# Second FFN: the Winograd weight sums of the down projection move from the vector engine to GpSimd

A Trainium2 kernel in raw Bass, reviewed for correctness before it was run.

## The reference

~~~python
import math
import jax, jax.numpy as jnp
from jax import lax
import numpy as np
D_MODEL = 1024
BATCH = 1
SEQ = 1024
DEPTH = 2
GRID_W = 64
CTX_LEN = 256
N_MIXERS = 2
MIXER_MLA = 0
MIXER_CONV = 1
N_HEADS = 8
QK_NOPE = 128
QK_ROPE = 64
V_HEAD = 128
Q_LORA = 256
KV_LORA = 128
CONV_W = 3
D_FF = ((8 * D_MODEL + 3 * 256 - 1) // (3 * 256)) * 256
ROPE_THETA = 10000.0
NORM_EPS = 1e-6
Q_BLOCK = 128
ATTN_SCALE = 1.0 / math.sqrt(QK_NOPE + QK_ROPE)
N_MLA_LAYERS = (DEPTH + N_MIXERS - 1) // N_MIXERS
N_CONV_LAYERS = DEPTH // N_MIXERS
kernel_name = "hybrid_mla_shortconv_dit_block"
def rmsnorm(x, w):
    xf = x.astype(jnp.float32)
    y = xf * lax.rsqrt(jnp.mean(xf * xf, axis=-1, keepdims=True) + NORM_EPS)
    return (y * w.astype(jnp.float32)).astype(x.dtype)
def modulate(h, shift, scale):
    return h * (1 + scale) + shift
def axial_angles(n_tok):
    rows = n_tok // GRID_W
    row, col = jnp.meshgrid(jnp.arange(rows), jnp.arange(GRID_W), indexing="ij")
    row = row.reshape(-1).astype(jnp.float32)
    col = col.reshape(-1).astype(jnp.float32)
    n_freq = QK_ROPE // 4
    freqs = ROPE_THETA ** (-jnp.arange(n_freq, dtype=jnp.float32) / n_freq)
    return row[:, None] * freqs, col[:, None] * freqs
def rotate_half(x, ang):
    x1, x2 = jnp.split(x, 2, axis=-1)
    cos, sin = jnp.cos(ang), jnp.sin(ang)
    return jnp.concatenate([x1 * cos - x2 * sin, x2 * cos + x1 * sin], axis=-1)
def axial_rope(x, ang_row, ang_col):
    extra = x.ndim - 3
    shp = (ang_row.shape[0],) + (1,) * extra + (ang_row.shape[1],)
    xr, xc = jnp.split(x.astype(jnp.float32), 2, axis=-1)
    out = jnp.concatenate([rotate_half(xr, ang_row.reshape(shp)),
                           rotate_half(xc, ang_col.reshape(shp))], axis=-1)
    return out.astype(x.dtype)
def mla_qkv(h, w_dq, q_norm, w_uq, w_dkv, kv_norm, w_ukv):
    b, n, _ = h.shape
    q = (rmsnorm(h @ w_dq, q_norm) @ w_uq).reshape(b, n, N_HEADS, QK_NOPE + QK_ROPE)
    kv_a = h @ w_dkv
    kv = (rmsnorm(kv_a[..., :KV_LORA], kv_norm) @ w_ukv).reshape(b, n, N_HEADS, QK_NOPE + V_HEAD)
    return (q[..., :QK_NOPE], q[..., QK_NOPE:],
            kv[..., :QK_NOPE], kv_a[..., KV_LORA:], kv[..., QK_NOPE:])
def attend(q_nope, q_rope, k_nope, k_rope, v):
    s = (jnp.einsum("bqhd,bkhd->bhqk", q_nope, k_nope)
         + jnp.einsum("bqhr,bkr->bhqk", q_rope, k_rope))
    p = jax.nn.softmax(s.astype(jnp.float32) * ATTN_SCALE, axis=-1).astype(v.dtype)
    return jnp.einsum("bhqk,bkhd->bqhd", p, v)
def mla_mixer(h_lat, h_ctx, w_dq, q_norm, w_uq, w_dkv, kv_norm, w_ukv, w_o,
              ang_row, ang_col, with_ctx_out):
    b, n, _ = h_lat.shape
    qn_l, qr_l, kn_l, kr_l, v_l = mla_qkv(h_lat, w_dq, q_norm, w_uq, w_dkv, kv_norm, w_ukv)
    qr_l = axial_rope(qr_l, ang_row, ang_col)
    kr_l = axial_rope(kr_l, ang_row, ang_col)
    qn_c, qr_c, kn_c, kr_c, v_c = mla_qkv(h_ctx, w_dq, q_norm, w_uq, w_dkv, kv_norm, w_ukv)
    k_nope = jnp.concatenate([kn_c, kn_l], axis=1)
    k_rope = jnp.concatenate([kr_c, kr_l], axis=1)
    v = jnp.concatenate([v_c, v_l], axis=1)
    nb = n // Q_BLOCK
    def to_blocks(t):
        return jnp.moveaxis(t.reshape(b, nb, Q_BLOCK, *t.shape[2:]), 1, 0)
    o = lax.map(lambda q: attend(q[0], q[1], k_nope, k_rope, v), (to_blocks(qn_l), to_blocks(qr_l)))
    o = jnp.moveaxis(o, 0, 1).reshape(b, n, N_HEADS * V_HEAD)
    y_lat = o @ w_o
    y_ctx = None
    if with_ctx_out:
        o_c = attend(qn_c, qr_c, kn_c, kr_c, v_c)
        y_ctx = o_c.reshape(b, h_ctx.shape[1], N_HEADS * V_HEAD) @ w_o
    return y_lat, y_ctx
def short_conv(h, w_in, w_conv, w_out):
    b_g, c_g, xv = jnp.split(h @ w_in, 3, axis=-1)
    u = lax.conv_general_dilated(c_g * xv, w_conv[:, None, :], window_strides=(1,),
                                 padding=[(CONV_W // 2, CONV_W // 2)],
                                 dimension_numbers=("NWC", "WIO", "NWC"),
                                 feature_group_count=D_MODEL)
    return (b_g * u) @ w_out
def swiglu(h, w_gate, w_up, w_down):
    return (jax.nn.silu(h @ w_gate) * (h @ w_up)) @ w_down
def setup_inputs(seed: int = 0) -> dict:
    key = jax.random.key(seed)
    ks = jax.random.split(key, 24)
    f32 = jnp.float32
    def nrm(k, shape, scale):
        return jax.random.normal(k, shape, f32) * scale
    def gain(k, shape):
        return 1.0 + 0.02 * jax.random.normal(k, shape, f32)
    d = D_MODEL
    return {
        "x": nrm(ks[0], (BATCH, SEQ, d), 1.0),
        "c": nrm(ks[1], (BATCH, d), 1.0),
        "ctx": nrm(ks[2], (BATCH, CTX_LEN, d), 1.0),
        "c_ctx": nrm(ks[3], (d,), 1.0),
        "ada_w": nrm(ks[4], (DEPTH, d, 6 * d), 0.5 * d ** -0.5),
        "ada_b": nrm(ks[5], (DEPTH, 6 * d), 0.02),
        "norm_mix": gain(ks[6], (DEPTH, d)),
        "norm_ffn": gain(ks[7], (DEPTH, d)),
        "mla_w_dq": nrm(ks[8], (N_MLA_LAYERS, d, Q_LORA), d ** -0.5),
        "mla_q_norm": gain(ks[9], (N_MLA_LAYERS, Q_LORA)),
        "mla_w_uq": nrm(ks[10], (N_MLA_LAYERS, Q_LORA, N_HEADS * (QK_NOPE + QK_ROPE)), Q_LORA ** -0.5),
        "mla_w_dkv": nrm(ks[11], (N_MLA_LAYERS, d, KV_LORA + QK_ROPE), d ** -0.5),
        "mla_kv_norm": gain(ks[12], (N_MLA_LAYERS, KV_LORA)),
        "mla_w_ukv": nrm(ks[13], (N_MLA_LAYERS, KV_LORA, N_HEADS * (QK_NOPE + V_HEAD)), KV_LORA ** -0.5),
        "mla_w_o": nrm(ks[14], (N_MLA_LAYERS, N_HEADS * V_HEAD, d), (N_HEADS * V_HEAD) ** -0.5),
        "conv_w_in": nrm(ks[15], (N_CONV_LAYERS, d, 3 * d), d ** -0.5),
        "conv_w": nrm(ks[16], (N_CONV_LAYERS, CONV_W, d), CONV_W ** -0.5),
        "conv_w_out": nrm(ks[17], (N_CONV_LAYERS, d, d), d ** -0.5),
        "ffn_w_gate": nrm(ks[18], (DEPTH, d, D_FF), d ** -0.5),
        "ffn_w_up": nrm(ks[19], (DEPTH, d, D_FF), d ** -0.5),
        "ffn_w_down": nrm(ks[20], (DEPTH, D_FF, d), D_FF ** -0.5),
        "final_norm": gain(ks[21], (d,)),
    }
def reference(x, c, ctx, c_ctx, ada_w, ada_b, norm_mix, norm_ffn,
              mla_w_dq, mla_q_norm, mla_w_uq, mla_w_dkv, mla_kv_norm, mla_w_ukv, mla_w_o,
              conv_w_in, conv_w, conv_w_out, ffn_w_gate, ffn_w_up, ffn_w_down, final_norm):
    d = D_MODEL
    ang_row, ang_col = axial_angles(x.shape[1])
    silu_c = jax.nn.silu(c)
    silu_cc = jax.nn.silu(c_ctx)
    for i in range(DEPTH):
        mixer = i % N_MIXERS
        j = i // N_MIXERS
        ctx_live = any(k % N_MIXERS == MIXER_MLA for k in range(i + 1, DEPTH))
        sh1, sc1, g1, sh2, sc2, g2 = jnp.split((silu_c @ ada_w[i] + ada_b[i])[:, None, :], 6, axis=-1)
        n_ctx_mod = 6 if ctx_live else (2 if mixer == MIXER_MLA else 0)
        mc = None
        if n_ctx_mod:
            mc = jnp.split(silu_cc @ ada_w[i][:, :n_ctx_mod * d] + ada_b[i][:n_ctx_mod * d], n_ctx_mod)
        h = modulate(rmsnorm(x, norm_mix[i]), sh1, sc1)
        if mixer == MIXER_MLA:
            h_c = modulate(rmsnorm(ctx, norm_mix[i]), mc[0], mc[1])
            y, y_c = mla_mixer(h, h_c, mla_w_dq[j], mla_q_norm[j], mla_w_uq[j], mla_w_dkv[j],
                               mla_kv_norm[j], mla_w_ukv[j], mla_w_o[j], ang_row, ang_col, ctx_live)
        else:
            y = short_conv(h, conv_w_in[j], conv_w[j], conv_w_out[j])
            y_c = None
            if ctx_live:
                h_c = modulate(rmsnorm(ctx, norm_mix[i]), mc[0], mc[1])
                y_c = short_conv(h_c, conv_w_in[j], conv_w[j], conv_w_out[j])
        x = x + g1 * y
        x = x + g2 * swiglu(modulate(rmsnorm(x, norm_ffn[i]), sh2, sc2),
                            ffn_w_gate[i], ffn_w_up[i], ffn_w_down[i])
        if ctx_live:
            ctx = ctx + mc[2] * y_c
            ctx = ctx + mc[5] * swiglu(modulate(rmsnorm(ctx, norm_ffn[i]), mc[3], mc[4]),
                                       ffn_w_gate[i], ffn_w_up[i], ffn_w_down[i])
    return rmsnorm(x, final_norm)
_drawn_inputs = setup_inputs
def setup_inputs(seed=0):
    import zlib
    import numpy as np
    out = dict(_drawn_inputs(seed))
    spreads = {}
    factors = {'ctx': 6.91,
     'norm_mix': 4.946,
     'norm_ffn': 6.331,
     'mla_q_norm': 8.0,
     'mla_kv_norm': 8.0,
     'final_norm': 2.752}
    for name, (base, spread) in spreads.items():
        noise = np.random.default_rng([zlib.crc32(name.encode()), seed]).standard_normal(out[name].shape)
        drawn = base * np.exp(spread * noise) if base else spread * noise
        out[name] = __import__('jax').numpy.asarray(drawn.astype(out[name].dtype))
    for name, factor in factors.items():
        out[name] = (out[name] * factor).astype(out[name].dtype)
    return out
~~~

## The kernel before

This version passed the check below.

Parts that the change does not touch are left out, as marked.

~~~python
from collections import defaultdict
from contextlib import ExitStack
import numpy as np
import concourse.bass as bass
from concourse import mybir
F32 = mybir.dt.float32
F32R = mybir.dt.float32r
ALU = mybir.AluOpType
ACT = mybir.ActivationFunctionType
AX_X = mybir.AxisListType.X
P = 128
D = 1024
T = 1024
TC = 256
TK = T + TC
KD = D // P
HT = 512
HEADS = 8
NOPE, ROPE, VH = 128, 64, 128
QL, KVL = 256, 128
QK = QL // P
FF = 2816
FFN_BLOCKS = FF // (2 * P)
CONV_BLOCKS = D // (2 * P)
EPS = 1e-6
SCALE = float(1.0 / np.sqrt(NOPE + ROPE))
KT = TK // P
HW = 2 * P + P + 2 * P
SHIFT1, SCALE1, GATE1, SHIFT2, SCALE2, GATE2 = range(6)
N_PE_MOD = 2 * KD
N_ATT_MOD = 4 * KD
PRO_TILES = 4
W_KV, W_KR, W_Q0, W_Q1 = range(PRO_TILES)
MASK16 = [(p + 16) % 32 for p in range(32)]
COND = 32
SEL_BANK = (4, 5)
# ... lines 37 to 55 left out
RING_KINDS = ("T", "OH", "B", "W", "R", "Q")
SPLIT_KINDS = {"T", "W", "Q"}
QUERY_STAGE = (("W", 0), ("R", 0), ("R", 1), ("Q", 0), ("Q", 1))
FOLLOW_AT = {4: ("W", 0), 6: ("Q", 0), 8: ("Q", 1)}
NORM_AT = {4: 0, 8: 1, 12: 2}
MOD_AT = {5: 0, 7: 1}
MOD_LAST = {1: (2, 0), 3: (2, 1), 5: (3, 0), 7: (3, 1)}
PARTS_AT = {6: (0,), 7: (1,), 8: (2,), 9: (3,), 0: (4,), 1: (5, 6), 2: (7,), 3: (8,), 4: (9, 10), 5: (11,)}
EXP_AT = {9: 0, 2: 1, 4: 2, 6: 3}
EARLY_PARTS = 4
# ... lines 66 to 111 left out
PRE_ITEMS = [("HW", -3, 0), ("UV", -3, 0), ("W", -3, 0), ("R", -3, 0), ("Q", -3, 0)]
FIRST_ITEMS = ([item for n in range(9) for item in
# ... lines 114 to 120 left out
QUERY_B_SUM, QUERY_B_ROWS = ("S", 0, 2), ("S", 0, 3)
QUERY_B_DIAG, QUERY_B_LAST = ("M", 0, 0), ("M", 0, 1)
TOK_ORDER = (2, 0, 1)
# ... lines 124 to 127 left out
J_XA, J_CTX, J_XB, J_QA, J_KVC, J_KVA, J_KVB, J_QB, J_MIX = range(9)
# ... lines 129 to 140 left out
AFTER = [(mod_col(0, SHIFT2), 2), (mod_col(1, SHIFT1), 3), (mod_col(1, SHIFT2), 4)]
GATES = [mod_col(0, GATE1), mod_col(0, GATE2), mod_col(1, GATE1), mod_col(1, GATE2)]
A, B = 0, 1
# ... lines 144 to 147 left out
CONV_AT = PRO_TILES + 8 + 6 * FFN_BLOCKS
# ... lines 149 to 172 left out
GATE, UP = 0, 1
WINO = FFN_BLOCKS - 1
KH = KD // 2
PRODUCTS = ((GATE, "A11"), (GATE, "A12"), (UP, "A11"), (UP, "A12"), (GATE, "S2"), (GATE, "S3"), (UP, "S2"),
            (UP, "S3"), (GATE, "S1"), (UP, "S1"), (GATE, "A22"), (UP, "A22"), (GATE, "S4"), (UP, "S4"))
PRODUCTS_END = ((GATE, "A11"), (GATE, "A12"), (UP, "A11"), (UP, "A12"), (GATE, "S2"), (GATE, "S3"), (UP, "S2"),
                (UP, "S3"), (GATE, "A22"), (UP, "A22"), (GATE, "S1"), (UP, "S1"), (GATE, "S4"), (UP, "S4"))
WINO_B = {"A11": "B11", "A12": "B21", "S4": "B22", "A22": "T4", "S1": "T1", "S2": "T2", "S3": "T3"}
SUMS = ("S3", "S1", "S2", "S4")
N_PROD = len(PRODUCTS)
READS = (("C11", GATE), ("C11", UP), ("U2", GATE), ("U3", GATE), ("U2", UP), ("U3", UP), ("U5", GATE), ("C22", GATE),
         ("U5", UP), ("C22", UP), ("C21", GATE), ("C21", UP), ("C12", GATE), ("C12", UP))
READS_END = (("C11", GATE), ("C11", UP), ("U2", GATE), ("U3", GATE), ("U2", UP), ("U3", UP), ("C21", GATE),
             ("C21", UP), ("U5", GATE), ("C22", GATE), ("U5", UP), ("C22", UP), ("C12", GATE), ("C12", UP))
READ_OF = {"C11": "A12", "U2": "S2", "U3": "S3", "C22": "S1", "U5": "S1", "C21": "A22", "C12": "S4"}
LAST_READ = {"A12": "C11", "S2": "U2", "S3": "U3", "S1": "C22", "A22": "C21", "S4": "C12"}
CORNERS = ("C11", "C22", "C21", "C12")
CORNERS_END = ("C11", "C21", "C22", "C12")
CORNER_F = {"C11": 0, "C12": 0, "C21": 1, "C22": 1}
CORNER_HALF = {"C11": 0, "C12": 1, "C21": 0, "C22": 1}
# ... lines 193 to 216 left out
TILES = tile_stream()
TILE_N = {key: n for n, (key, _, _) in enumerate(TILES)}
TILE_SLOT = {key: slot for key, _, slot in TILES}
# ... lines 220 to 222 left out
PJ_CONV = PJ_F0 + 8
PJ_F1 = PJ_CONV + 12 * CONV_BLOCKS
GL_F0 = 16
GL_CONV = GL_F0 + 4 * FFN_BLOCKS
GL_F1 = GL_CONV + 4 * CONV_BLOCKS
DOWN = 2
DUO_FIRST = tuple((mat, name) for mat in (GATE, UP) for name in ("A11", "A12")) \
    + tuple((mat, name) for name in ("S2", "S3", "S1", "S4", "A22") for mat in (GATE, UP))
DUO = ((GATE, "A11"), (UP, "A11"), (DOWN, "P1"), (GATE, "A12"), (UP, "A12"), (DOWN, "P6"), (GATE, "S2"), (UP, "S2"),
       (DOWN, "P7"), (GATE, "S3"), (UP, "S3"), (DOWN, "P4"), (GATE, "S1"), (UP, "S1"), (DOWN, "P2"), (GATE, "S4"),
       (UP, "S4"), (DOWN, "P5"), (GATE, "A22"), (UP, "A22"), (DOWN, "P3"))
DUO_LAST = ((GATE, "A11"), (UP, "A11"), (DOWN, "P1"), (GATE, "A12"), (UP, "A12"), (DOWN, "P6"), (GATE, "S2"),
            (DOWN, "P7"), (UP, "S2"), (DOWN, "P4"), (GATE, "S3"), (DOWN, "P2"), (UP, "S3"), (DOWN, "P5"), (GATE, "A22"),
            (DOWN, "P3"), (UP, "A22"), (GATE, "S1"), (UP, "S1"), (GATE, "S4"), (UP, "S4"))
DUO_END = WINO - 1
DUO_RING = [(n, key) for n in range(WINO) for key in (DUO_FIRST if n == 0 else DUO_LAST if n == DUO_END else DUO)]
DUO_AT = {at: N_PROD * WINO + n for n, at in enumerate(DUO_RING)}
DUO_PROD = {at: N_PROD * WINO + n + 1 for n, at in enumerate(at for at in DUO_RING if at[1][0] != DOWN)}
DOWNS = ("P1", "P6", "P7", "P4", "P2", "P5", "P3")
DOWN_B = {"P1": "C11", "P6": "T2", "P7": "T3", "P4": "T4", "P2": "C21", "P5": "C12", "P3": "C22"}
DOWN_X = {"P1": (0, A), "P6": (0, B), "P7": (4, B), "P4": (4, A), "P2": (0, A), "P5": (4, B), "P3": (0, B)}
CHAIN = ("A11", "S2", "S3", "A22")
FAR = ("P1", "P6", "P4", "P5")
NEAR = ("P7", "P2", "P3")
KEPT = ("A11", "S2", "S3")
DUO_CORNERS, DUO_CORNERS_END = ("C11", "C22", "C12", "C21"), ("C11", "C21", "C22", "C12")
READ_AT = {"C11": "A12", "C22": "S1", "C12": "S4", "C21": "A22"}
TOPS = ("C11", "C22", "T3", "C12", "T2", "C21", "T4")
LOWS = ("C11", "T2", "T3", "C21", "T4", "C12", "C22")
T_SUMS = ("T3", "C12", "T2", "T4")
KEPT_F0, CORNER_IN_F0, PAIR_TOP_F0 = 2 * WINO, 14 * WINO, 4 * WINO
W_SUMS = ("P5", "P6", "P7", "P3")
# ... lines 255 to 266 left out
def t_sum_n(n, what):
    return 4 * n + T_SUMS.index(what) + 1
def w_sum_n(n, name):
    return 4 * (n - 1) + W_SUMS.index(name) + 1
def far_n(n, name, m):
    return 16 * (n - 1) + 4 * FAR.index(name) + m
UNITS = ((A, 0), (A, 1), (B, 0), (B, 1))
PAIR_A = [(f, k) for k in range(KD - 2) for f in range(2)] + [(f, k) for f in range(2) for k in range(KD - 2, KD)]
PAIR_B = [(0, 0), (0, 1), (0, 2), (1, 0)] + [(f, k - 2 * f) for k in range(3, KD) for f in (1, 0)] + [(1, KD - 2), (1, KD - 1)]
CONV_E = (("c", A, 0), ("x", A, 0), ("b", A, 0), ("c", A, 1), ("x", A, 1), ("b", A, 1),
          ("c", B, 0), ("x", B, 0), ("c", B, 1), ("x", B, 1), ("b", B, 0), ("b", B, 1))
E_AT = {key: n for n, key in enumerate(CONV_E)}
CS_AT = {key: n for n, key in enumerate(key for key in CONV_E if key[0] != "x")}
ZM_AT = {key: n for n, key in enumerate(key for key in CONV_E if key[0] == "x")}
N_F0_MOD = 6 * KD
ROWS_OF = {s: range(6 * s - 6, 6 * s) for s in range(1, WINO - 1)}
CONV_FIRST = (("c", 0), ("x", 0), ("b", 0), ("c", 1), ("x", 1), ("b", 1))
CONV_SLOT = {("c", 0): 0, ("x", 0): 1, ("b", 0): 6, ("c", 1): 2, ("x", 1): 3, ("b", 1): 7}
PASSES = HEADS // 2 - 1
QT = HT // 2
QUARTER = (slice(HT, HT + QT), slice(HT + QT, T))
PART = (slice(0, QT), slice(QT, HT))
def near_xe(n, name, m):
    return 8 * (D_F1 + 2) + 12 * (n - 1) + 4 * NEAR.index(name) + m + 1
D_END = down_at(2 * WINO - 1) + 2
# ... lines 292 to 299 left out
RING_FIRST = len(ring_items(PRE_ITEMS + FIRST_ITEMS))
RING_PASS = len(ring_items([item for gb in range(4) for item in group_script(gb, False)]))
RING_LAST = len(ring_items([item for gb in range(4) for item in group_script(gb, True)]))
LAST_QUERY = RING_FIRST + PASSES * RING_PASS - 1
RING_ALL = RING_FIRST + PASSES * RING_PASS + RING_LAST + 1
PREP = {(1, 1): ("wo", 0), (1, 3): ("wo", 1), (1, 4): ("o", 0, A), (1, 6): ("o", 1, A),
        (1, 8): ("o", 2, A), (1, 9): ("o", 3, A), (2, 1): ("wo", 2), (2, 6): ("wo", 3), (3, 3): ("o", 0, B), (3, 4): ("o", 1, B), (3, 5): ("o", 2, B), (3, 6): ("o", 3, B)}
PREP_LOW = {((2, 7) if what == ("wo", 3) else at): what for at, what in PREP.items()}
def build(nc, x_t, ctx_t, cc, c_row, ada_pe, ada_rows, vec, consts, rope, head_w, stream, out_t):
# ... lines 309 to 432 left out
    def slabs(t, at):
        return t[:, at:at + 2, :].rearrange("p s (q n) -> p (s q) n", n=HT)
    def duo_src(n, mat, name):
        if name in ("S2", "P7"):
            return op_full[:, DUO_AT[n, (mat, name)] % 4, :]
# ... lines 438 to 462 left out
    ps = ctx.enter_context(nc.psum_tensor("ps", [P, 8, 512], F32))
    flat = ps[:].rearrange("p b n -> p (b n)")
    def sem(name):
        return ctx.enter_context(nc.semaphore("s_" + name))
# ... lines 467 to 503 left out
    dn_q, xe_q = sem("dn_q"), sem("xe_q")
    down_p, pair_low, pair_sum, w_sum = (sem(n) for n in "down_p pair_low pair_sum w_sum".split())
    kept, corner_in, pair_top = part_1, part_in, corner_top
    far_set, far_in = sem("far_set"), [sem(f"far_in{k}") for k in range(4)]
    def ring_free(eng, at):
        was = at - 4 - N_PROD * WINO
        if was < 0:
            eng.wait_ge(prod, at - 3)
            return
        n, key = DUO_RING[was]
        if key[0] == DOWN:
            eng.wait_ge(down_p, down_pd(n, key[1]))
        else:
# ... lines 517 to 531 left out
    HALF = (slice(0, HT), slice(HT, T))
    ALL = slice(None)
# ... lines 534 to 549 left out
    SOURCES = {"a": (x0[0], x0_hi[0], x0_lo[0], HT, 0), "ctx": (ctx_sb, ctx_hi, ctx_lo, TC, KD),
# ... lines 551 to 585 left out
    def _(sp):
        C = Counts()
# ... lines 588 to 685 left out
        def down_in(s):
            at = f0_at if s < WINO else f1_at
            sp.wait_ge(dn, 8 * (down_at(s) + 2))
            for f in range(2):
                sp.dma_start(w_lo_f[:, 4 + f, :], stream[at(6 * (s % WINO + 1) + 4 + f)]).then_inc(in_dn[f], 16)
        def quads_first(s):
            for f in range(2):
                for mat in (GATE, UP):
                    quad_in(s, mat, f)
        def wino_in(s):
# ... lines 696 to 701 left out
            for mat in (GATE, UP):
                sp.wait_ge(op_l, product_n(s, mat, "A22") + 1)
                quad_in(s + 1, mat, 1)
            for n in rows[4:5]:
                modf_in(n)
            sp.wait_ge(op_l, product_n(s, GATE, "S4") + 1)
            quad_in(s + 1, GATE, 0)
            for n in rows[5:]:
                modf_in(n)
            down_in(s)
            sp.wait_ge(op_l, product_n(s, UP, "S4") + 1)
            quad_in(s + 1, UP, 0)
            for n in ROWS_OF.get(s + 1, ())[:1]:
                modf_in(n)
        def down_raw_in(n):
            at, dst = f1_at(6 * (n + 1) + 4), w_lo_f if n == DUO_END else w_hi_f
            for f in range(2):
                sp.dma_start(dst[:, 4 + f, :], stream[at + f]).then_inc(in_dn[f], 16)
        def duo_in(n):
            s = WINO + n
            if n == DUO_END:
                sp.wait_ge(down_p, down_pd(n, "P2"))
                down_raw_in(n)
                return
            for mat in (GATE, UP):
                sp.wait_ge(op_l, DUO_AT[n, (mat, "S4")] + 1)
                quad_in(s + 1, mat, 0)
            sp.wait_ge(op_l, DUO_AT[n, (GATE, "A22")] + 1)
            quad_in(s + 1, GATE, 1)
            if n == 0:
                sp.wait_ge(dn, 8 * (D_F1 + 2))
                down_raw_in(n)
            sp.wait_ge(op_l, DUO_AT[n, (UP, "A22")] + 1)
            quad_in(s + 1, UP, 1)
            if n > 0:
                sp.wait_ge(op_l, DUO_AT[n, (DOWN, "P3")] + 1)
                down_raw_in(n)
        stream_in(12, 14)
# ... lines 740 to 744 left out
        for free, names in (("S2", (("c", 0), ("x", 0))), ("S3", (("b", 0), ("b", 1))), ("A22", (("c", 1), ("x", 1)))):
            sp.wait_ge(prod, product_n(WINO - 1, UP, free) + 1)
            for key in names:
                n = CONV_FIRST.index(key)
                sp.dma_start(w_lo_f[:, CONV_SLOT[key], :], stream[conv_in_at(3 * key[1] + "cxb".index(key[0]))])\
                    .then_inc(in_cv[n], 16)
        sp.wait_ge(op_l, product_n(WINO - 1, GATE, "S4") + 1)
        stream_in(14, len(TILES))
        sp.wait_ge(t_lo, len(TILES))
# ... lines 754 to 768 left out
    def _(pe):
        C = Counts()
# ... lines 771 to 1114 left out
        def one_product(s, mat, name, job=None):
            n = product_n(s, mat, name)
            pe.wait_ge(op_l, n + 1)
            if at_first(s) and name in ("S2", "S3", "S1", "A22"):
                pe.wait_ge(b_l, 4 * (s // WINO) + ("S2", "S3", "S1", "A22").index(name) + 1)
# ... lines 1120 to 1262 left out
        def duo_product(n, mat, name, job=None):
            at = DUO_AT[n, (mat, name)]
            pe.wait_ge(op_l, at + 1)
            if mat == DOWN:
                what = DOWN_B[name]
                pe.wait_ge(pair_low, low_n(n - 1, what))
                for m in range(4):
                    down_read(pe, n, name, m)
                    mm3(ps[:, 4 + m, :], (op_hi, op_lo), (ALL, at % 4, slice(m * P, (m + 1) * P)),
                        pair_op[home(n - 1, what)], ALL, True, True, name not in ("P1", "P2", "P5")).then_inc(down_p, 1)
                return
            bank_read_duo(n, mat, name)
# ... lines 1275 to 1283 left out
        def down_end_duo():
            for at, corner in enumerate(("C11", "C21")):
                pe.wait_ge(pair_low, low_n(DUO_END, corner))
                for m in range(4):
                    if at == 0:
                        pe.wait_ge(xe, near_xe(DUO_END, "P3", m))
                    last = mm3(ps[:, 4 + m, :], (w_hi, w_lo), (ALL, 4 + at, slice(m * P, (m + 1) * P)),
                               pair_op[home(DUO_END, corner)], ALL, at == 0, at == 1)
# ... lines 1292 to 1383 left out
    def _(act):
        C = Counts()
# ... lines 1386 to 1630 left out
        def down_top(s, f):
            act.wait_ge(in_dn[f], 16 * (s + 1))
            copy(w_hi[:, 4 + f, :], w_lo_f[:, 4 + f, :]).then_inc(dn_h, 1)
        def wino_block(s, jobs_a):
# ... lines 1635 to 1719 left out
        def duo_top(n, mat, name):
            at = DUO_AT[n, (mat, name)]
            if mat == DOWN:
                if name in W_SUMS:
                    act.wait_ge(w_sum, w_sum_n(n, name))
                else:
                    act.wait_ge(in_dn[0 if name == "P1" else 1], 16 * (WINO + n))
            elif name in SUMS:
                act.wait_ge(op_sum, sum_n(WINO + n, mat, name))
            else:
                act.wait_ge(in_q[2 * mat + (name == "A22")], 16 * (WINO + n + 1))
            ring_free(act, at)
            copy(op_hi[:, at % 4, :], duo_src(n, mat, name)).then_inc(op_h, 1)
        def duo_tops(n, first, end):
            order = DUO_FIRST if n == 0 else DUO_LAST if n == DUO_END else DUO
            for key in order[first:end]:
                duo_top(n, *key)
        def keep(n, mat, name):
            act.wait_ge(prod, DUO_PROD[n, (mat, name)])
            if n > 0:
                act.wait_ge(down_p, down_pd(n, {"A11": "P1", "S2": "P6", "S3": "P7"}[name]))
            place = home(n, {"A11": "C11", "S2": "C12", "S3": "C22"}[name])
            copy(pair_full[place][mat][:], ps[:, duo_bank(mat, name), :]).then_inc(kept, 1)
        def pair_gate(n, corner):
            place = pair_full[home(n, corner)][GATE][:]
            if corner == "C21":
                act.wait_ge(prod, DUO_PROD[n, (GATE, "A22")])
                if n > 0:
                    act.wait_ge(down_p, down_pd(n, "P5"))
                src = ps[:, duo_bank(GATE, "A22"), :]
            else:
# ... lines 1751 to 1793 left out
        def duo_block(n, jobs_a):
# ... lines 1795 to 1799 left out
            duo_tops(n, 4, 6)
            far_out(n, "P1")
            keep(n, GATE, "A11")
            keep(n, UP, "A11")
            duo_tops(n, 6, 8)
            pair_gate(n, "C11")
            far_out(n, "P6")
            if n == DUO_END:
                duo_last(jobs_a)
# ... lines 1809 to 1818 left out
            duo_tops(n, 14, 15)
            far_out(n, "P4")
            duo_tops(n, 15, 16)
            pair_gate(n, "C22")
# ... lines 1823 to 1826 left out
            duo_tops(n, 19, 21)
            far_out(n, "P5")
            duo_tops(n + 1, 0, 1)
            for what in ("T3", "C12", "T2"):
# ... lines 1831 to 1834 left out
        def duo_last(jobs_a):
# ... lines 1836 to 1842 left out
            duo_tops(n, 12, 13)
            far_out(n, "P4")
            duo_tops(n, 13, 14)
            keep(n, GATE, "S3")
            duo_tops(n, 14, 16)
            keep(n, UP, "S3")
            duo_tops(n, 16, 17)
            far_out(n, "P5")
            duo_tops(n, 17, 18)
            act.wait_ge(op_l, DUO_AT[n, (DOWN, "P3")] + 1)
            for f in range(2):
                act.wait_ge(in_dn[f], 16 * 2 * WINO)
                copy(w_hi[:, 4 + f, :], w_lo_f[:, 4 + f, :]).then_inc(dn_h, 1)
            pair_gate(n, "C21")
# ... lines 1857 to 1860 left out
            for m in range(4):
                far_landed(act, n, "P5", m)
            for m in range(KD):
                squares_of(jobs_a, D_END, m)
# ... lines 1865 to 2017 left out
    def _(dve):
        C = Counts()
        def own(ins):
            ins.then_inc(v, 1)
            C.add("v")
            dve.wait_ge(v, C.at("v"))
        def lo_part(dst, full, hi):
            return nc.vector.tensor_tensor(dst, full, hi.bitcast(F32), ALU.subtract)
        def job_diag(j):
            n = job_cols(j) // P
# ... lines 2028 to 2049 left out
        def scaled_lows(of, first, end):
            top, low, row = (sw_hi, sw_lo, 1) if of == "lat" else (cw_hi, cw_lo, 0)
            at = 2 * KD if of == "ctx" else 0 if first == W_Q0 else KD
            for k in range(KD):
                dve.wait_ge(sw_top, at + k + 1)
                nc.vector.scalar_tensor_tensor(out=k_cols(low, first, end, k), in0=k_cols(pw, first, end, k),
                                               scalar=svec[:, row, k:k + 1],
                                               in1=k_cols(top, first, end, k).bitcast(F32),
                                               op0=ALU.mult, op1=ALU.subtract).then_inc(sw_low, 1)
        def ada_row_out(group, bank):
            dve.wait_ge(ada_mm, 2 * group + 2)
# ... lines 2061 to 2152 left out
        def to_x(d, m, gate):
            half = d % 2
            if d == D_END and m % 4 == 0:
                for name in ("P4",) if m else ("P1",):
                    for k in range(4):
                        far_landed(dve, DUO_END, name, k)
# ... lines 2159 to 2359 left out
        def h_low(turn, half, k):
            shift, _ = AFTER[turn]
            dve.wait_ge(h_top, KD * (2 * turn + half) + k + 1)
            nc.vector.scalar_tensor_tensor(out=h[1][:, k, HALF[half]], in0=tmp[k % 2][:],
                                           scalar=mods[:, shift + k:shift + k + 1], in1=h[0][:, k, HALF[half]].bitcast(F32),
                                           op0=ALU.add, op1=ALU.subtract).then_inc(n_lo, 1)
        def h_chunks(turn, half, first, end):
            for k in range(first, end):
# ... lines 2368 to 2402 left out
        def operand_low(s, n):
            mat, name = products_of(s)[n]
            at = N_PROD * s + n
            dve.wait_ge(op_h, at + 1)
            lo_part(op_lo[:, at % 4, :], operand_a(s, mat, name), op_hi[:, at % 4, :]).then_inc(op_l, 1)
        def sums(s, mat):
            a11, a12, a21, a22 = (operand_a(s, mat, name) for name in ("A11", "A12", "A21", "A22"))
            s2 = operand_a(s, mat, "S2")
            at = product_n(s, mat, "S2")
            dve.wait_ge(in_q[2 * mat + 1], 16 * (s + 1))
            nc.vector.tensor_tensor(a11, a11, a21, ALU.subtract).then_inc(op_sum, 1)
            nc.vector.tensor_tensor(a21, a21, a22, ALU.add).then_inc(op_sum, 1)
            dve.wait_ge(op_sum, sum_n(s, mat, "S3"))
            dve.wait_ge(prod, at - 3)
            nc.vector.tensor_tensor(s2, a22, a11, ALU.subtract).then_inc(op_sum, 1)
            dve.wait_ge(op_sum, sum_n(s, mat, "S2"))
            nc.vector.tensor_tensor(a12, a12, s2, ALU.subtract).then_inc(op_sum, 1)
        def b_part(phase, name):
            b11, b21 = operand_b["B11"], operand_b["B21"]
# ... lines 2422 to 2424 left out
            if name == "T3":
                nc.vector.tensor_tensor(b22, b22, b12, ALU.subtract).then_inc(b_sum, 1)
            elif name == "T1":
                own(nc.vector.tensor_tensor(b12, b12, b11[0].bitcast(F32), ALU.subtract))
                nc.vector.tensor_tensor(b12, b12, b11[1].bitcast(F32), ALU.subtract).then_inc(b_sum, 1)
            elif name == "T2":
                dve.wait_ge(pj, unit_pj(phase, 0, 2))
# ... lines 2432 to 2434 left out
            else:
                dve.wait_ge(pj, unit_pj(phase, 0, 3))
                dve.wait_ge(b_sum, done + operand_b_n["T2"])
                own(nc.vector.tensor_tensor(t4, b21[0].bitcast(F32), t2, ALU.subtract))
        def b_part_end():
            t4 = operand_full["T4"]
# ... lines 2441 to 2628 left out
                if s == WINO - 2:
                    dve.wait_ge(modf_c, N_F0_MOD)
                    own(nc.vector.tensor_tensor(mods[:, 48:96], mods[:, 48:96], adab[:, 48:96], ALU.add))
                    scale_vec(3, mods[:, mod_col(1, SCALE1):mod_col(1, SCALE1) + KD], 2).then_inc(sv_set, 1)
                    scale_vec(4, mods[:, mod_col(1, SCALE2):mod_col(1, SCALE2) + KD], 3).then_inc(sv_set, 1)
        def duo_low(n, mat, name):
            at = DUO_AT[n, (mat, name)]
            dve.wait_ge(op_h, at + 1)
            lo_part(op_lo[:, at % 4, :], duo_src(n, mat, name), op_hi[:, at % 4, :]).then_inc(op_l, 1)
        def duo_lows(n, first, end):
            order = DUO_FIRST if n == 0 else DUO_LAST if n == DUO_END else DUO
            for key in order[first:end]:
                duo_low(n, *key)
        def duo_sums(n, mat):
            a11, a12, a21, a22, s2 = (duo_src(n, mat, name) for name in ("A11", "A12", "A21", "A22", "S2"))
            s = WINO + n
            dve.wait_ge(in_q[2 * mat + 1], 16 * (s + 1))
            nc.vector.tensor_tensor(a11, a11, a21, ALU.subtract).then_inc(op_sum, 1)
            nc.vector.tensor_tensor(a21, a21, a22, ALU.add).then_inc(op_sum, 1)
            dve.wait_ge(op_sum, sum_n(s, mat, "S3"))
            ring_free(dve, DUO_AT[n, (mat, "S2")])
            nc.vector.tensor_tensor(s2, a22, a11, ALU.subtract).then_inc(op_sum, 1)
            dve.wait_ge(op_sum, sum_n(s, mat, "S2"))
            nc.vector.tensor_tensor(a12, a12, s2, ALU.subtract).then_inc(op_sum, 1)
        def down_sum(n, name):
            a11, a21 = w_hi_f[:, 4, 0:HT], w_hi_f[:, 4, HT:D]
            a12, a22 = w_hi_f[:, 5, 0:HT], w_hi_f[:, 5, HT:D]
            if name == "P5":
                for f in range(2):
                    dve.wait_ge(in_dn[f], 16 * (WINO + n))
                ins = nc.vector.tensor_tensor(a21, a21, a22, ALU.add)
            elif name == "P6":
                dve.wait_ge(w_sum, w_sum_n(n, "P5"))
                ins = nc.vector.tensor_tensor(a11, a21, a11, ALU.subtract)
            elif name == "P7":
                dve.wait_ge(w_sum, w_sum_n(n, "P6"))
                ring_free(dve, DUO_AT[n, (DOWN, "P7")])
                ins = nc.vector.tensor_tensor(duo_src(n, DOWN, "P7"), a22, a11, ALU.subtract)
            else:
                ins = nc.vector.tensor_tensor(a12, a12, a11, ALU.subtract)
            ins.then_inc(w_sum, 1)
        def corner_part(n, corner, mat):
            dve.wait_ge(prod, DUO_PROD[n, (mat, READ_AT[corner])])
            dve.wait_ge(kept, kept_n(n, mat, {"C11": "A11", "C22": "S3", "C12": "S2"}[corner]))
            place = pair_full[home(n, corner)][mat][:]
            nc.vector.tensor_tensor(place, place, ps[:, duo_bank(mat, READ_AT[corner]), :], ALU.add)\
                .then_inc(corner_in, 1)
        def pair_mult(n, corner):
            gate, up = (pair_full[home(n, corner)][mat][:] for mat in (GATE, UP))
            dve.wait_ge(corner_act, duo_corner(n, corner))
            if corner == "C21":
                dve.wait_ge(prod, DUO_PROD[n, (UP, "A22")])
                src = ps[:, duo_bank(UP, "A22"), :]
            else:
                dve.wait_ge(corner_in, read_at(n, corner, UP))
                src = up
            nc.vector.tensor_tensor(up, src, gate, ALU.mult).then_inc(corner_full, 1)
        def pair_lower(n, what):
            dve.wait_ge(pair_top, top_n(n, what))
            place = home(n, what)
            lo_part(pair_op[place][1][:], pair_full[place][1][:], pair_op[place][0][:]).then_inc(pair_low, 1)
        def pair_diff(n, what):
            c11, c12, c22, c21, t2 = (pair_full[home(n, name)][1][:] for name in ("C11", "C12", "C22", "C21", "T2"))
            dst = pair_full[home(n, what)][1][:]
            if n == 0:
                dve.wait_ge(dn, 8 * (D_F1 + 2))
            else:
                dve.wait_ge(down_p, down_pd(n, {"T3": "P4", "C12": "P5", "T2": "P2", "T4": "P3"}[what]))
            if what == "T3":
                dve.wait_ge(corner_full, duo_corner(n, "C12"))
                ins = nc.vector.tensor_tensor(dst, c22, c12, ALU.subtract)
            elif what == "C12":
                ins = nc.vector.tensor_tensor(dst, c12, c11, ALU.subtract)
            elif what == "T2":
                dve.wait_ge(pair_sum, t_sum_n(n, "C12"))
                ins = nc.vector.tensor_tensor(dst, c22, c12, ALU.subtract)
            else:
                dve.wait_ge(corner_full, duo_corner(n, "C21"))
                ins = nc.vector.tensor_tensor(dst, c21, t2, ALU.subtract)
            ins.then_inc(pair_sum, 1)
        def near_out(n, name, gate):
            first, half = DOWN_X[name]
            for m in range(4):
                dve.wait_ge(down_p, down_pd(n, name) - 3 + m)
                if name != "P7":
                    far_landed(dve, n, {"P2": "P1", "P3": "P6"}[name], m)
                elif n > 1:
                    far_landed(dve, n - 1, "P5", m)
                row = first + m
                nc.vector.scalar_tensor_tensor(out=x[:, row, HALF[half]], in0=ps[:, 4 + m, :],
# ... lines 2719 to 2746 left out
            b_low("f1", "T4")
            for m in range(4, KD):
                to_x(D_F1 + 1, m, gate)
            corner_part(0, "C22", GATE)
            corner_part(0, "C22", UP)
            pair_mult(0, "C22")
            duo_lows(0, 13, 14)
            duo_lows(1, 0, 1)
            corner_part(0, "C12", GATE)
            duo_lows(1, 1, 2)
            corner_part(0, "C12", UP)
            pair_mult(0, "C12")
            for what in ("T3", "C12", "T2"):
                pair_diff(0, what)
            pair_lower(0, "C11")
            pair_mult(0, "C21")
            duo_lows(1, 2, 3)
        def duo_block(n, gate, job_a):
            if n == 0:
                duo_first(gate)
                return
            pair_diff(n - 1, "T4")
            duo_lows(n, 3, 4)
            pair_lower(n - 1, "T2")
            down_sum(n, "P5")
            down_sum(n, "P6")
            duo_lows(n, 4, 5)
            pair_lower(n - 1, "T3")
            pair_lower(n - 1, "C21")
            duo_lows(n, 5, 6)
            duo_sums(n, GATE)
            duo_lows(n, 6, 7)
            if n == DUO_END:
                duo_last(gate, job_a)
                return
            duo_sums(n, UP)
            corner_part(n, "C11", GATE)
            duo_lows(n, 7, 8)
            corner_part(n, "C11", UP)
            down_sum(n, "P7")
            pair_mult(n, "C11")
            duo_lows(n, 8, 9)
            for what in ("T4", "C12", "C22"):
                pair_lower(n - 1, what)
            duo_lows(n, 9, 11)
            near_out(n, "P7", gate)
            duo_lows(n, 11, 15)
            down_sum(n, "P3")
            duo_lows(n, 15, 16)
            corner_part(n, "C22", GATE)
            duo_lows(n, 16, 17)
            corner_part(n, "C22", UP)
            near_out(n, "P2", gate)
            duo_lows(n, 17, 18)
            pair_mult(n, "C22")
            duo_lows(n, 18, 19)
            corner_part(n, "C12", GATE)
            duo_lows(n, 19, 20)
            corner_part(n, "C12", UP)
            pair_mult(n, "C12")
            for what in ("T3", "C12", "T2"):
                pair_diff(n, what)
            duo_lows(n, 20, 21)
            pair_lower(n, "C11")
            duo_lows(n + 1, 0, 2)
            pair_mult(n, "C21")
            duo_lows(n + 1, 2, 3)
            near_out(n, "P3", gate)
        def duo_last(gate, job_a):
            n = DUO_END
            down_sum(n, "P7")
            duo_lows(n, 7, 8)
            corner_part(n, "C11", GATE)
            duo_sums(n, UP)
            duo_lows(n, 8, 9)
            corner_part(n, "C11", UP)
            pair_mult(n, "C11")
            pair_lower(n - 1, "T4")
            duo_lows(n, 9, 10)
            pair_lower(n - 1, "C12")
            pair_lower(n - 1, "C22")
            duo_lows(n, 10, 11)
            near_out(n, "P7", gate)
            duo_lows(n, 11, 12)
            down_sum(n, "P3")
            duo_lows(n, 12, 15)
            near_out(n, "P2", gate)
            duo_lows(n, 15, 16)
            pair_lower(n, "C11")
            duo_lows(n, 16, 18)
            for f in range(2):
                dve.wait_ge(dn_h, 2 * WINO + f + 1)
                lo_part(w_lo[:, 4 + f, :], w_lo_f[:, 4 + f, :], w_hi[:, 4 + f, :]).then_inc(dn_l, 1)
            near_out(n, "P3", gate)
            duo_lows(n, 18, 20)
            pair_mult(n, "C21")
            pair_lower(n, "C21")
            duo_lows(n, 20, 21)
            corner_part(n, "C22", GATE)
            for m in range(KD):
                to_x(D_END, m, gate)
            corner_part(n, "C22", UP)
            pair_mult(n, "C22")
            corner_part(n, "C12", GATE)
            pair_lower(n, "C22")
            dve.wait_ge(corner_in, read_at(n, "C12", GATE))
            job_diag(job_a)
            corner_part(n, "C12", UP)
            pair_mult(n, "C12")
# ... lines 2856 to 2871 left out
        def to_x_last(q, m):
            if q == 0 and m == 4:
                for k in range(4):
                    far_landed(dve, DUO_END, "P5", k)
            dve.wait_ge(dn_q, last_n(q, m))
            nc.vector.scalar_tensor_tensor(out=x[:, m, QUARTER[q]], in0=ps[:, last_bank(m), PART[q]],
# ... lines 2878 to 3037 left out
        final()
    @block.gpsimd
    def _(pool):
        C = Counts()
        def add_squares(j, m, cols):
            C.add("sqd", 2 if m == 1 else 1)
            pool.wait_ge(sqd, C.at("sqd"))
            C.add("sqa")
            nc.gpsimd.tensor_tensor(acc_of(j)[:, 0:cols], acc_of(j)[:, 0:cols], sq_of(j, C.n["sqa"])[:, 0:cols],
                                    ALU.add).then_inc(sqa, 1)
            pool.wait_ge(sqa, C.at("sqa"))
        def rotate(a, b, half, done):
            pool.wait_ge(in_tab, 16)
            nc.gpsimd.tensor_tensor(a, a, tab[:, 0, HALF[half]], ALU.mult).then_inc(gp, 1)
            nc.gpsimd.tensor_tensor(b, b, tab[:, 1, HALF[half]], ALU.mult).then_inc(gp, 1)
            C.add("gp", 2)
            pool.wait_ge(gp, C.at("gp"))
            nc.gpsimd.tensor_tensor(a, a, b, ALU.add).then_inc(done, 1)
        pool.wait_ge(kr_sh, 1)
        rotate(rsb[1][:], rsh[1][:], 0, kr_rot)
        def rotate_queries(k):
            C.add("q_sh")
            pool.wait_ge(q_sh, C.at("q_sh"))
            rotate(qsb[k][:], qsh[k][:], k, q_rot)
        def group(gb, last_pass):
            for kind, _, k in group_script(gb, last_pass):
                if kind == "R":
                    rotate_queries(k)
        rotate_queries(0)
        for kind, _, k in FIRST_ITEMS:
            if kind == "R":
                rotate_queries(k)
        passes = HEADS // 2 - 1
        with pool.Fori(0, passes) as i:
            C.enter(i, {"q_sh": 2, "gp": 4})
            for gb in range(4):
                group(gb, False)
            C.leave(passes)
        for gb in range(4):
            group(gb, True)
        def squares_sum(j):
            for m in range(1, KD):
                add_squares(j, m, HT)
        squares_sum(J_MIX)
        squares_sum(J_MIX + 1)
        for j in range(J_MIX + 2, J_MIX + 6):
            squares_sum(j)
        for n in range(1, WINO):
            for name in FAR:
                for m in range(4):
                    at = far_n(n, name, m)
                    row, half = DOWN_X[name][0] + m, DOWN_X[name][1]
                    if name == "P5":
                        pool.wait_ge(xe, near_xe(n, "P7", m))
                    elif n == 1:
                        pool.wait_ge(xe, xe_at(D_F1 + half, row))
                    elif name == "P4":
                        far_landed(pool, n - 1, "P4", m)
                    else:
                        pool.wait_ge(xe, near_xe(n - 1, "P2" if name == "P1" else "P3", m))
                    pool.wait_ge(far_set, at + 1)
                    nc.gpsimd.dma_start(x[:, row, HALF[half]], far[at % 4][:], accum_op=ALU.add)\
                        .then_inc(far_in[at % 4], 16)
        squares_sum(J_MIX + 6)
        def add_last(q, m):
            C.add("sqd", 2 if m == 1 else 1)
            pool.wait_ge(sqd, C.at("sqd"))
            C.add("sqa")
            total = acc[(J_MIX + 7) % 2][:, PART[q]]
            nc.gpsimd.tensor_tensor(total, total, sq[C.n["sqa"] % 2][:, PART[q]], ALU.add).then_inc(sqa, 1)
            pool.wait_ge(sqa, C.at("sqa"))
        for q in range(2):
            for m in range(1, KD // 2):
                add_last(q, m)
        for q in range(2):
            pool.wait_ge(st_rs, J_MIX + 8 + q)
            for m in range(KD - 2, KD):
                pool.wait_ge(fin_a, 2 * q + m - KD + 3)
                nc.gpsimd.tensor_tensor(x[:, m, QUARTER[q]], x[:, m, QUARTER[q]], rstd[B][:, PART[q]], ALU.mult)\
                    .then_inc(fin_p, 1)
def kernel(x, c, ctx, c_ctx, ada_w, ada_b, norm_mix, norm_ffn, mla_w_dq, mla_q_norm, mla_w_uq, mla_w_dkv,
# ... lines 3119 to 3175 left out
    aps = [nc.dram_tensor(name, a.shape, F32, kind="ExternalInput").ap() for name, a in arrays.items()]
    out_t = nc.dram_tensor("out_t", (D, T), F32, kind="ExternalOutput").ap()
# ... lines 3178 to 3181 left out
~~~

## The change

In the merged gate/up/down blocks of the second FFN, the four sums over raw down-projection weights (S1, S2, S3 and S4, feeding P5, P6, P7 and P3) used to run on the vector engine between operand lows and corner work. This version issues them on GpSimd, whose stream there holds only the accumulating `far` DMAs. That shortens the busy vector stream. The vector engine's program order is replaced by explicit waits on `op_l` before a11 and a12 are overwritten, and `w_sum` still tells the scalar engine when a sum is ready.

~~~diff
--- before.py
+++ after.py
@@ -2649,25 +2649,8 @@
             ring_free(dve, DUO_AT[n, (mat, "S2")])
             nc.vector.tensor_tensor(s2, a22, a11, ALU.subtract).then_inc(op_sum, 1)
             dve.wait_ge(op_sum, sum_n(s, mat, "S2"))
             nc.vector.tensor_tensor(a12, a12, s2, ALU.subtract).then_inc(op_sum, 1)
-        def down_sum(n, name):
-            a11, a21 = w_hi_f[:, 4, 0:HT], w_hi_f[:, 4, HT:D]
-            a12, a22 = w_hi_f[:, 5, 0:HT], w_hi_f[:, 5, HT:D]
-            if name == "P5":
-                for f in range(2):
-                    dve.wait_ge(in_dn[f], 16 * (WINO + n))
-                ins = nc.vector.tensor_tensor(a21, a21, a22, ALU.add)
-            elif name == "P6":
-                dve.wait_ge(w_sum, w_sum_n(n, "P5"))
-                ins = nc.vector.tensor_tensor(a11, a21, a11, ALU.subtract)
-            elif name == "P7":
-                dve.wait_ge(w_sum, w_sum_n(n, "P6"))
-                ring_free(dve, DUO_AT[n, (DOWN, "P7")])
-                ins = nc.vector.tensor_tensor(duo_src(n, DOWN, "P7"), a22, a11, ALU.subtract)
-            else:
-                ins = nc.vector.tensor_tensor(a12, a12, a11, ALU.subtract)
-            ins.then_inc(w_sum, 1)
         def corner_part(n, corner, mat):
             dve.wait_ge(prod, DUO_PROD[n, (mat, READ_AT[corner])])
             dve.wait_ge(kept, kept_n(n, mat, {"C11": "A11", "C22": "S3", "C12": "S2"}[corner]))
             place = pair_full[home(n, corner)][mat][:]
@@ -2767,10 +2750,8 @@
                 return
             pair_diff(n - 1, "T4")
             duo_lows(n, 3, 4)
             pair_lower(n - 1, "T2")
-            down_sum(n, "P5")
-            down_sum(n, "P6")
             duo_lows(n, 4, 5)
             pair_lower(n - 1, "T3")
             pair_lower(n - 1, "C21")
             duo_lows(n, 5, 6)
@@ -2782,17 +2763,15 @@
             duo_sums(n, UP)
             corner_part(n, "C11", GATE)
             duo_lows(n, 7, 8)
             corner_part(n, "C11", UP)
-            down_sum(n, "P7")
             pair_mult(n, "C11")
             duo_lows(n, 8, 9)
             for what in ("T4", "C12", "C22"):
                 pair_lower(n - 1, what)
             duo_lows(n, 9, 11)
             near_out(n, "P7", gate)
             duo_lows(n, 11, 15)
-            down_sum(n, "P3")
             duo_lows(n, 15, 16)
             corner_part(n, "C22", GATE)
             duo_lows(n, 16, 17)
             corner_part(n, "C22", UP)
@@ -2813,9 +2792,8 @@
             duo_lows(n + 1, 2, 3)
             near_out(n, "P3", gate)
         def duo_last(gate, job_a):
             n = DUO_END
-            down_sum(n, "P7")
             duo_lows(n, 7, 8)
             corner_part(n, "C11", GATE)
             duo_sums(n, UP)
             duo_lows(n, 8, 9)
@@ -2827,9 +2805,8 @@
             pair_lower(n - 1, "C22")
             duo_lows(n, 10, 11)
             near_out(n, "P7", gate)
             duo_lows(n, 11, 12)
-            down_sum(n, "P3")
             duo_lows(n, 12, 15)
             near_out(n, "P2", gate)
             duo_lows(n, 15, 16)
             pair_lower(n, "C11")
@@ -3081,10 +3058,34 @@
         squares_sum(J_MIX)
         squares_sum(J_MIX + 1)
         for j in range(J_MIX + 2, J_MIX + 6):
             squares_sum(j)
+        def down_sum(n, name):
+            a11, a21 = w_hi_f[:, 4, 0:HT], w_hi_f[:, 4, HT:D]
+            a12, a22 = w_hi_f[:, 5, 0:HT], w_hi_f[:, 5, HT:D]
+            if name == "P5":
+                for f in range(2):
+                    pool.wait_ge(in_dn[f], 16 * (WINO + n))
+                ins = nc.gpsimd.tensor_tensor(a21, a21, a22, ALU.add)
+            elif name == "P6":
+                pool.wait_ge(w_sum, w_sum_n(n, "P5"))
+                pool.wait_ge(op_l, DUO_AT[n, (DOWN, "P1")] + 1)
+                ins = nc.gpsimd.tensor_tensor(a11, a21, a11, ALU.subtract)
+            elif name == "P7":
+                pool.wait_ge(w_sum, w_sum_n(n, "P6"))
+                ring_free(pool, DUO_AT[n, (DOWN, "P7")])
+                ins = nc.gpsimd.tensor_tensor(duo_src(n, DOWN, "P7"), a22, a11, ALU.subtract)
+            else:
+                pool.wait_ge(op_l, DUO_AT[n, (DOWN, "P2")] + 1)
+                ins = nc.gpsimd.tensor_tensor(a12, a12, a11, ALU.subtract)
+            ins.then_inc(w_sum, 1)
         for n in range(1, WINO):
+            down_sum(n, "P5")
+            down_sum(n, "P6")
             for name in FAR:
+                if name == "P4":
+                    down_sum(n, "P7")
+                    down_sum(n, "P3")
                 for m in range(4):
                     at = far_n(n, name, m)
                     row, half = DOWN_X[name][0] + m, DOWN_X[name][1]
                     if name == "P5":
~~~

## The check

The check is the build for the chip, then a run in the instruction-level simulator with its race detector on. The run must end, and the outputs must be finite and agree with the reference within bounds. The ways it can end:

A. it passes
B. a data race: two accesses to the same memory (SBUF, PSUM or DRAM) that nothing orders, a PSUM bank conflict among them
C. a semaphore race: a wait that different increments can meet, or an increment or clear that is not ordered with a wait and can change what the wait sees
D. deadlock or hang: instructions wait on each other for ever, whether the build finds the cycle, the simulator stops, or the run times out
E. NaN or inf turns up in an output or on the way
F. wrong values: finite, but they differ from the reference by more than the check allows
G. a read of memory that was never written or still holds another tile's data, or an access out of bounds
H. the build refuses the kernel: no space, an operand or instruction that the hardware rules do not allow, or a check of the builder such as low-precision accumulation
I. the chip stops the program with an error

## The review, before the run

The main risk is a move between in-order streams: every data hazard needs a semaphore, and the new place in the GpSimd stream must agree with what the other engines wait for.

**Data ordering**
- a21 (P5 sum): written after `pool.wait_ge(in_dn[f], 16 * (WINO + n))`. No product reads raw a21. Safe.
- a11 (P6 sum): raw readers are P1's top on ACT and P1's low on DVE. `pool.wait_ge(op_l, DUO_AT[n, (DOWN, "P1")] + 1)` covers both, since the low itself waits on `op_h`. Safe.
- a12 (P3 sum): the wait on P2's low covers both readers. S2 in a11 is complete because P7's sum already waited for P6's `w_sum`. Safe.
- `op_full` slot for P7: in blocks 3 to 8 the last S2 or P7 in it is G S2 of block n-2; in block 9 (slot 329 % 4 = 1) it is P7 of block 8. `ring_free(pool, ...)` waits for a product whose low comes after those reads. The next sum written to the slot, a DVE S2 sum for blocks 1 to 7, follows P7's own low. Safe.
- Reload of `w_hi_f`: `down_raw_in(n)` waits for P3's low, which follows P3's top, `w_sum` and so all four sums. The next `in_dn` increments are therefore ordered after GpSimd's wait. Safe.
- `w_sum` has one producer, in the order P5, P6, P7, P3, matching `W_SUMS`. Four per block, n = 1..9. Safe.
- Operands are fp32 in SBUF with no PSUM, so GpSimd may run them. The arithmetic is the same.

**Stream order, blocks 1 to 8**
GpSimd runs sums P5 and P6, far P1, far P6, sums P7 and P3, far P4, far P5. The far P6 DMAs wait on `far_set`, which ACT raises in `far_out(n, "P6")`. In `DUO`, entries 6 and 7 are G S2 and U S2, and P7 is entry 8. So `duo_tops(n, 6, 8)` needs no P7 sum, `far_out(n, "P6")` runs, and only then does ACT ask for P7. P3's sum waits for P2's low, whose top ACT issues before `far_out(n, "P4")`. No cycle.

**Stream order, block 9 (`DUO_END`)**
`duo_tops` picks `DUO_LAST`: 0 G A11, 1 U A11, 2 P1, 3 G A12, 4 U A12, 5 P6, 6 G S2, **7 P7**, 8 U S2. ACT's shared code is:

`duo_tops(n, 6, 8)` / `pair_gate(n, "C11")` / `far_out(n, "P6")` / `if n == DUO_END: duo_last(jobs_a)`

Entry 7 is now P7's top. Since P7 is in `W_SUMS`, ACT waits for `w_sum_n(9, "P7")` = 4·8 + 2 + 1 = 35 before it reaches `far_out(9, "P6")`.

GpSimd has raised `w_sum` to 34 with P5 and P6 and sent the four far P1 DMAs. It then enters far P6 with at = 16·8 + 4 = 132 and waits for `far_set` ≥ 133. P1 of block 9 brought `far_set` to 132; the next increment is ACT's `far_out(9, "P6")`. The sum that would make 35 stands behind `if name == "P4":`, after these DMAs.

So ACT waits for GpSimd's P7 sum, and GpSimd waits for ACT's P6 evacuation. DVE stops in `duo_lows(n, 7, 8)` waiting for `op_h` 330, and PE stops waiting for that low. Nothing else raises `w_sum` or `far_set`.

The old code had no such cycle: `duo_last` on DVE began with `down_sum(n, "P7")`, which depended on no far DMA. The new loop uses one position for both entry orders. In block 9, P7's sum would have to come before far P6.

Blocks 1 to 8 show no earlier race or bad value, and the waits do not look like a build problem. The place that deserves least trust is `if name == "P4":` at n = `DUO_END`.

Chances: A 4, B 3, C 2, D 87, E 0.5, F 1, G 1, H 1, I 0.5.

Forecast: D.

## The result

The version deadlocked.

~~~text
DeadlockException: Deadlock detected!
simulate(): machine quiescent with 6 timeline(s) still parked — deadlock:
  core 0 I-12520: parked on SemWait { wait: SyncWait { sync_type: semaphore, id: 211, ant_name: Some("s_op_l"), wait_mode: sem_ge_imm, wait_value: Some(330), wait_reg: None }, receive_overhead_ns: 12 }
  core 0 I-16449: parked on SemWait { wait: SyncWait { sync_type: semaphore, id: 248, ant_name: Some("s_w_sum"), wait_mode: sem_ge_imm, wait_value: Some(35), wait_reg: None }, receive_overhead_ns: 4 }
  core 0 I-21599: parked on SemWait { wait: SyncWait { sync_type: semaphore, id: 210, ant_name: Some("s_op_h"), wait_mode: sem_ge_imm, wait_value: Some(330), wait_reg: None }, receive_overhead_ns: 7 }
  core 0 I-21601: parked on DeviceAcquire { device: Engine { engine: DVE, component: WAIT_STAGE }, role: OTHER, parts: DeviceParts { mask: 65535, mode: 0 } }
  core 0 I-22486: parked on SemWait { wait: SyncWait { sync_type: semaphore, id: 249, ant_name: Some("s_far_set"), wait_mode: sem_ge_imm, wait_value: Some(133), wait_reg: None }, receive_overhead_ns: 8 }
  core 0 I-811: parked on SemWait { wait: SyncWait { sync_type: semaphore, id: 245, ant_name: Some("s_down_p"), wait_mode: sem_ge_imm, wait_value: Some(244), wait_reg: None }, receive_overhead_ns: 0 }
  Core 0: ACT waits for PL, PL waits for ACT.
  The program has branches, so an instruction said to be still to come may never run.
  Core 0: ACT is stuck at I-16449 (EventSemaphore, just before kernel.py:1732): s_w_sum (Sem248) is 34 and must be >= 35. PL I-22498 (TensorTensor, kernel.py:3076) would add 1, but comes 8 instructions after I-22486, where PL is stuck; 1 more instruction would add to it.
  Core 0: PL is stuck at I-22486 (DMACopy, kernel.py:3100): s_far_set (Sem249) is 132 and must be >= 133. ACT I-16455 (Activation, kernel.py:1768) would add 1, but comes 4 instructions after I-16449, where ACT is stuck; 11 more instructions would add to it.
  Core 0: PE is stuck at I-12520 (EventSemaphore, just before kernel.py:559): s_op_l (Sem211) is 329 and must be >= 330. DVE I-21599 (TensorTensor, kernel.py:2025) would add 1, but DVE is stuck at it; 13 more instructions would add to it.
  Core 0: SP is stuck at I-811 (DMACopy, kernel.py:719): s_down_p (Sem245) is 232 and must be >= 244. PE I-12523 (Matmult, kernel.py:561) would add 1, but comes 3 instructions after I-12520, where PE is stuck; 19 more instructions would add to it.
[cut]
~~~

## The repair

A later version passed the same check. Against the failing version:

~~~diff
--- before.py
+++ after.py
@@ -3076,21 +3076,20 @@
                 ins = nc.gpsimd.tensor_tensor(duo_src(n, DOWN, "P7"), a22, a11, ALU.subtract)
             else:
                 pool.wait_ge(op_l, DUO_AT[n, (DOWN, "P2")] + 1)
                 ins = nc.gpsimd.tensor_tensor(a12, a12, a11, ALU.subtract)
             ins.then_inc(w_sum, 1)
         for n in range(1, WINO):
             down_sum(n, "P5")
             down_sum(n, "P6")
             for name in FAR:
-                if name == "P4":
-                    down_sum(n, "P7")
-                    down_sum(n, "P3")
+                if name in ("P6", "P4"):
+                    down_sum(n, "P7" if name == "P6" else "P3")
                 for m in range(4):
                     at = far_n(n, name, m)
                     row, half = DOWN_X[name][0] + m, DOWN_X[name][1]
                     if name == "P5":
                         pool.wait_ge(xe, near_xe(n, "P7", m))
                     elif n == 1:
                         pool.wait_ge(xe, xe_at(D_F1 + half, row))
                     elif name == "P4":
                         far_landed(pool, n - 1, "P4", m)
~~~

## Why

**The fault**

The new GpSimd loop gives the P7 sum one place for all nine blocks:

`for name in FAR:` / `if name == "P4":` / `down_sum(n, "P7")`

FAR is P1, P6, P4, P5, so the sum is issued after the four far P6 DMAs. In `DUO` P7 is entry 8 and in `DUO_LAST` it is entry 7. That one place is what block 9 cannot stand.

**Code order in block 9**

- ACT runs `duo_tops(n, 6, 8)`, then `pair_gate(n, "C11")`, then `far_out(n, "P6")`, then `duo_last(jobs_a)`. For n = `DUO_END` entries 6 and 7 are G S2 and P7. P7's top waits on `w_sum` because P7 is in `W_SUMS`. So the P7 wait stands before the P6 evacuation.
- GpSimd runs the P5 and P6 sums, far P1, far P6, then the P7 and P3 sums, then far P4. So the far P6 wait stands before the P7 sum.

ACT therefore waits for GpSimd's later P7 sum, and GpSimd waits for ACT's later `far_out`.

**The arithmetic**

- `w_sum_n(9, "P7")` is 4·8 + 2 + 1 = 35. Eight full blocks and two sums give 34. The tool reports 34 against 35 for ACT.
- `far_n(9, "P6", 0)` is 16·8 + 4 = 132, so the wait is for 133. The tool reports 132 against 133 for PL. It places the missing TensorTensor after PL's stop and the missing Activation after ACT's stop.
- Ring entries before block 9 are 14·10 + 14 + 8·21 = 322, so P7 is entry 329. PE waits for `op_l` 330 and DVE for `op_h` 330.
- `down_p` stands at 8·28 + 8 = 232, with block 9's P1 and P6 done. SP waits for 244, which is P2 complete (224 + 20).

PE, DVE and SP are followers. The cycle is ACT and GpSimd alone, as "ACT waits for PL, PL waits for ACT" says.

Blocks 1 to 8 do not close it. There entries 6 and 7 are G S2 and U S2, so `far_out(n, "P6")` follows without needing the P7 sum. The counts 132 and 34 show that the run reached block 9.

**The repair**

`if name in ("P6", "P4"):` with `down_sum(n, "P7" if name == "P6" else "P3")` issues the P7 sum before the far P6 DMAs. The P3 sum stays before far P4.

In block 9 the P7 sum's own waits are for `w_sum` 34, which GpSimd raised itself, and for the ring slot of entry 325, the G A12 product. It stands behind the far P1 DMAs, which GpSimd had already passed when the failing run stopped. ACT and DVE supply that entry's top and low before entry 7. So 35 is reached without the P6 evacuation, ACT goes on to `far_out(9, "P6")`, and the DMAs proceed.

In blocks 1 to 8 the moved sum waits for the U A12 product (entry 4), also earlier than the P6 evacuation. The repair cures the cycle: it reorders one engine's stream, removes no wait and weakens no threshold.

The `op_l` waits added before the P6 and P3 sums, the bodies of `down_sum` and the removals on DVE are unchanged by the repair, so the fault lies in the place of the P7 sum and not in them.

**Not settled**

The runs do not show whether moving the P7 sum only in block 9 would pass (not run). Whether the move to GpSimd makes the kernel faster is not shown. The bodies of `far_out` and `far_landed` are left out, so `far_out`'s increment of `far_set` rests on the tool's line about the Activation.

## On a chip

It would hang on a chip too, though no chip run is shown: the cycle lies in semaphore waits that the code itself emits on in-order streams, so it does not depend on the checker. The Trainium skill ("Debugging Trainium Hangs") names an unsatisfiable set of semaphore waits as a usual cause of a kernel hang, and its page "DMA: Bandwidth & Descriptors" says that a DMA's semaphore wait is held on the issuing sequencer, so GpSimd cannot pass the far P6 DMA to reach the sum.

## The review in hindsight

The review named the cycle, the block, the two engines and the values 35 and 133 that the tool then printed. The deciding step was to apply the slice `duo_tops(n, 6, 8)` to both entry orders. In `DUO` it covers G S2 and U S2, while in `DUO_LAST` it covers G S2 and P7. It then set ACT's order (P7 top before `far_out(n, "P6")`) against GpSimd's order (far P6 before the P7 sum).

It also treated blocks 1 to 8 apart and found them free of the cycle, which the counts at the stop bear out. Its statement that P7's sum would have to come before far P6 in block 9 is what the repair does, there for every block. It did not list SP among the parked engines; SP only follows and the verdict did not depend on it.

## What to carry to other kernels

When work moves from one in-order engine to another, write out the new engine's stream and check what already stands in front of each moved instruction, not only the data hazards of the instruction itself. A wait for an engine's later instruction, while that engine waits for something later in the waiter's own stream, is a deadlock even if every count balances, unless something else can meet one of the two waits. Where a loop has a special order for its first or last trip, index each shared slice into each order separately; here eight blocks ran and the ninth, with P7 one entry earlier, stopped.
